# A change to a kernel

A Trainium2 kernel in Tile. Each change is traced through the code before it is run; then its result is given, and at the end why.

## The inputs

From the reference program:

~~~python
D_MODEL = 1024
BATCH = 1
SEQ = 256
DEPTH = 1
DEC_BATCH = 1
DEC_SEQ = 2048
PAST_LEN = 512
GRID_W = 64
EXPAND = 2
D_MIX = EXPAND * D_MODEL
D_SSD = D_MIX // 2
D_CONF = D_MIX - D_SSD
SSD_HEAD_DIM = 64
SSD_HEADS = D_SSD // SSD_HEAD_DIM
SSD_GROUPS = 2
HEADS_PER_GROUP = SSD_HEADS // SSD_GROUPS
D_STATE = 128
SSD_CONV_W = 5
SSD_CONV_CH = D_SSD + 2 * SSD_GROUPS * D_STATE
CHUNK = 128
N_DIR = 2
CONF_CONV_W = 31
EPS = 1e-6
I_Z = D_SSD
I_XBC = I_Z + SSD_CONV_CH
I_DT = I_XBC + N_DIR * SSD_HEADS
I_GA = I_DT + D_CONF
I_GB = I_GA + D_CONF
IN_COLS = I_GB + D_CONF
kernel_name = "hybrid_ssd_conformer_diffusion_step"
_drawn_inputs = setup_inputs
def setup_inputs(seed: int = 0) -> dict:
    key = jax.random.key(seed)
    ks = jax.random.split(key, 24)
    f32 = jnp.float32
    nrm = lambda k, shape, s: jax.random.normal(k, shape, f32) * s
    dt0 = jnp.exp(jax.random.uniform(ks[12], (DEPTH, N_DIR, SSD_HEADS), f32,
                                     np.log(1e-3).astype(np.float32), np.log(1e-1).astype(np.float32)))
    return {
        "x_prompt": nrm(ks[0], (BATCH, SEQ, D_MODEL), 1.0),
        "x_sample": nrm(ks[1], (DEC_BATCH, DEC_SEQ, D_MODEL), 1.0),
        "state_ssd": nrm(ks[2], (DEC_BATCH, DEPTH, N_DIR, SSD_HEADS, SSD_HEAD_DIM, D_STATE), 0.1),
        "c": nrm(ks[3], (DEC_BATCH, D_MODEL), 1.0),
        "c_ctx": nrm(ks[4], (D_MODEL,), 1.0),
        "w_mod": nrm(ks[5], (DEPTH, D_MODEL, 3 * D_MODEL), 0.2 * D_MODEL ** -0.5),
        "b_mod": nrm(ks[6], (DEPTH, 3 * D_MODEL), 0.02),
        "g_pre": 1.0 + nrm(ks[7], (DEPTH, D_MODEL), 0.1),
        "g_post": 1.0 + nrm(ks[8], (DEPTH, D_MODEL), 0.1),
        "w_in": nrm(ks[9], (DEPTH, D_MODEL, IN_COLS), D_MODEL ** -0.5),
        "ssd_conv_w": nrm(ks[10], (DEPTH, SSD_CONV_W, SSD_CONV_CH), SSD_CONV_W ** -0.5),
        "ssd_conv_b": nrm(ks[11], (DEPTH, SSD_CONV_CH), 0.01),
        "ssd_a_log": jnp.log(jax.random.uniform(ks[13], (DEPTH, N_DIR, SSD_HEADS), f32, 1.0, 16.0)),
        "ssd_dt_bias": dt0 + jnp.log(-jnp.expm1(-dt0)),
        "ssd_d": 1.0 + nrm(ks[14], (DEPTH, SSD_HEADS), 0.1),
        "ssd_norm_g": 1.0 + nrm(ks[15], (DEPTH, D_SSD), 0.1),
        "conf_conv_w": nrm(ks[16], (DEPTH, CONF_CONV_W, D_CONF), CONF_CONV_W ** -0.5),
        "conf_conv_b": nrm(ks[17], (DEPTH, D_CONF), 0.01),
        "conf_ln_g": 1.0 + nrm(ks[18], (DEPTH, D_CONF), 0.1),
        "conf_ln_b": nrm(ks[19], (DEPTH, D_CONF), 0.01),
        "w_out": nrm(ks[20], (DEPTH, D_MIX, D_MODEL), D_MIX ** -0.5),
    }
def setup_inputs(seed=0):
    import zlib
    import numpy as np
    out = dict(_drawn_inputs(seed))
    spreads = {}
    factors = {'state_ssd': 8.0,
     'g_post': 5.111,
     'ssd_conv_b': 3.146,
     'ssd_d': 7.882,
     'ssd_norm_g': 5.106,
     'conf_conv_b': 8.0,
     'conf_ln_g': 8.0,
     'conf_ln_b': 64.0}
    for name, (base, spread) in spreads.items():
        noise = np.random.default_rng([zlib.crc32(name.encode()), seed]).standard_normal(out[name].shape)
        drawn = base * np.exp(spread * noise) if base else spread * noise
        out[name] = __import__('jax').numpy.asarray(drawn.astype(out[name].dtype))
    for name, factor in factors.items():
        out[name] = (out[name] * factor).astype(out[name].dtype)
    return out
~~~

## The kernel

This version passes the check below. Parts that the changes do not touch are left out, as marked.

~~~python
from contextlib import ExitStack
import concourse.bass as bass
import concourse.tile as tile
from concourse import mybir
from concourse.masks import make_identity
from concourse._compat import with_exitstack
F32 = mybir.dt.float32
F32R = mybir.dt.float32r
BF16 = mybir.dt.bfloat16
AF = mybir.ActivationFunctionType
ALU = mybir.AluOpType
MUL, ADD, SUB, MAX, MIN = ALU.mult, ALU.add, ALU.subtract, ALU.max, ALU.min
PSUM = bass.MemoryType.PSUM
DRAM = bass.MemoryType.DRAM
P = 128
D = 1024
KT = D // P
NH = 16
HD = 64
NT = 18
NCTX = 2
LAT = 2048
EPS = 1e-6
HT = (10, 8)
TOK = (0, 256, 768, 1280, 1792)
BNS = (256, 512, 512, 512, 512)
ORDER = ((1, 2, 0), (3, 4))
SLOT = (0, 1, 2, 2, 1)
RAWO = (2, 260, 772, 130, 642)
NF = 3
PREP = 16
Z0, XBC0, DT0, GA0, GB0, GS0 = 0, 1024, 2560, 2592, 3616, 4640
WCOL = [c + j * 128 for c, n in ((XBC0, 12), (GA0, 8), (GB0, 8), (Z0, 8), (GS0, 8)) for j in range(n)]
NCT = 12
N1 = 1280
N2 = 1152
# ... lines 37 to 43 stand in the diff
    steps, x, y = [], 0, 0
    for _ in range(na + nb):
        if y * na >= x * nb and x < na or y >= nb:
            steps.append(a)
            x += 1
        else:
            steps.append(b)
            y += 1
    return steps
def take(gen, n):
    for _ in range(n):
        yield next(gen, None)
class InOrder:
    def __init__(self, tc, eng):
        self._tc, self._eng, self.on = tc, eng, False
    def here(self, name, *a, **k):
        return self._tc.keep_in_program_order(getattr(self._eng, name)(*a, **k))
    def __getattr__(self, name):
        f = getattr(self._eng, name)
        if not self.on:
            return f
        return lambda *a, **k: self._tc.keep_in_program_order(f(*a, **k))
@with_exitstack
# ... lines 67 to 74 stand in the diff
    def bank(tag, name):
        return psp.tile([P, 512], F32, tag=tag, name=name, bufs=3 if tag == "mm" else 5)
    def dram(name, shape):
        return drp.tile(shape, F32, tag=name, name=name)
    XB = [dram(f"xb{h}", [NCT * P, n]) for h, n in ((0, N1), (1, N2))]
    HALO = dram("halo", [NCT, P, 130])
    ZS = [dram(f"zs{h}", [D, HT[h] * P]) for h in range(2)]
    GL = [dram(f"gl{j}", [P, NT * P]) for j in range(KT)]
    GS = [dram(f"gs{h}", [D, HT[h] * P]) for h in range(2)]
    CV = dram("cv", [D, NT * P])
    YP = [dram(f"yp{i}", [P, D]) for i in range(NT)]
    ST = [dram(f"st{i}", [P, D]) for i in range(NT)]
    LT = [dram(f"lt{h}", [HT[h] * 32, P]) for h in range(2)]
    EL = [dram(f"el{h}", [HT[h] * 32, P]) for h in range(2)]
    GGD = dram("ggd", [2, D])
    WHD = [dram(f"whd{t}", [P, D]) for t in range(len(WCOL))]
    WLD = [dram(f"wld{t}", [P, D]) for t in range(len(WCOL))]
    def xb_slice(i, c0, n):
        h = 0 if i < 9 else 1
        off = i * P if i < 2 else (258 + (i - 2) * P if i < 9 else (i - 9) * P)
        return XB[h][c0 * P:(c0 + n) * P, off:off + P].rearrange("(c p) t -> p c t", p=P)
    def place(i):
        return (0, i) if i < HT[0] else (1, i - HT[0])
    def chan_slice(buf, i):
        h, il = place(i)
        return buf[h][:, il * P:(il + 1) * P].rearrange("(c p) t -> p c t", p=P)
# ... lines 101 to 107 stand in the diff
    DMA.dma_start(cv, cols)
    nhalf = const.tile([P, 1], F32, name="nhalf")
    G.memset(nhalf, -0.5)
    ones = const.tile([P, P], F32, name="ones")
    G.memset(ones, 1.0)
    eTb = const.tile([P, NT, NH], F32, name="eTb")
    S1 = const.tile([P, 2, KT], F32, name="S1")
    SH = const.tile([P, 2, KT], F32, name="SH")
    b3 = lambda t: t.rearrange("p (h c) -> p h c", c=HD)
    bh = lambda t: t.unsqueeze(2).to_broadcast([P, 8, HD])
    def rstd_of(pool, ms, name):
        r = pool.tile([P, 1], F32, tag="rstd", name=name, bufs=4)
        G.tensor_tensor(r, ms, nhalf, ALU.pow)
        return r
    def decay_rows(dst, i, d):
        h, il = place(i)
        r0 = il * 32 + d * NH
        for j in range(2):
            src = EL[h][r0:r0 + NH, :].rearrange("(q j) l -> j q l", j=2)[j]
            DMA.dma_start(dst[j * HD:(j + 1) * HD], src.partition_broadcast(HD))
    def state_out(d, Ssrc, out):
        for g in range(2):
            ps = bank("ss", f"so{d}{g}")
            for c in range(4):
                T.transpose(ps[:, c * P:(c + 1) * P], Ssrc[g][:, c * P:(c + 1) * P], ident)
            so = out(f"son{d}{g}")
            S.copy(so, ps)
            DMA.dma_start(new_state[d, g * 8:(g + 1) * 8].rearrange("(c h) p n -> (h p) c n", h=2),
                          so.rearrange("p (c n) -> p c n", n=P))
    def state_in(d, Sdst, st):
        DMA.dma_start(st, state0[d].rearrange("(c h) p n -> (h p) c n", h=2))
        for g in range(2):
            ps = bank("ss", f"si{d}{g}")
            for c in range(4):
                T.transpose(ps[:, c * P:(c + 1) * P], st[:, 4 * g + c, :], ident)
            S.copy(Sdst[g], ps)
    ph_h = ExitStack()
    wp = ph_h.enter_context(tc.tile_pool(name="wp", bufs=1, side="right"))
    evp = ph_h.enter_context(tc.tile_pool(name="evp", bufs=1, side="right"))
    ph_b = [ExitStack() for _ in range(3)]
    hps = [None] * 3
    for b in (2, 1, 0):
        hps[b] = ph_b[b].enter_context(tc.tile_pool(name=f"hp{b}", bufs=1, side="right"))
    ph_a = ExitStack()
    pa = ph_a.enter_context(tc.tile_pool(name="pa", bufs=1))
    ph_c = ExitStack()
    cp = ph_c.enter_context(tc.tile_pool(name="cp", bufs=1, side="right"))
    def ev(name):
        return evp.tile([P, 512], F32, tag="ev", name=name, bufs=3)
    def big(name):
        return cp.tile([P, D], F32, tag="x4", name=name, bufs=3)
    def slab(name):
# ... lines 160 to 166 stand in the diff
    cfb2 = pa.tile([P, 8], F32, name="cfb2")
# ... lines 168 to 174 stand in the diff
    WB = pa.tile([P, NT, 32], F32, name="WB")
    WS = pa.tile([P, NT, 32], F32, name="WS")
    Sf = [pa.tile([P, 512], F32, name=f"Sf{g}") for g in range(2)]
    csl = cv[:, C_C:C_C + 16].rearrange("p (a k) -> p a k", k=8)
    S.activation(sc, csl, AF.Tanh, scale=0.5)
    V.tensor_scalar(sc, sc, 0.5, 0.5, MUL, ADD)
    V.tensor_tensor(sc, sc, csl, MUL)
    xin = {}
    def load_x(b):
# ... lines 184 to 229 stand in the diff
        hh = hps[SLOT[b]].tile([P, KT, BN], F32R, tag="a", name=f"hh{b}")
        hl = hps[SLOT[b]].tile([P, KT, BN], F32R, tag="b", name=f"hl{b}")
        out[b] = (hh, hl)
        a = 1 if b == 0 else 0
        rs = []
        ts = {}
        def load_t(k):
# ... lines 237 to 259 stand in the diff
        pr = bank("ss", f"pr{b}")
        for t in range(nt):
# ... lines 262 to 279 stand in the diff
    def dt_block(b, hb):
        o, BN = TOK[b], BNS[b]
        nt = BN // P
        hh, hl = hb[b]
        pd = bank("ss", f"pd{b}")
        for k in range(KT):
            w = wdt[:, k * 64:k * 64 + P]
            T.matmul(pd[:, :BN], w, hh[:, k, :], start=(k == 0), stop=False)
            T.matmul(pd[:, :BN], w, hl[:, k, :], start=False, stop=(k == KT - 1))
            if k % 2:
                yield
        d4 = ev(f"d4_{b}")
        S.copy(d4[:, :BN], pd[:, :BN])
        yield
        yield
        pt = bank("ss", f"pdt{b}")
        for t in range(nt):
            T.transpose(pt[:, t * P:(t + 1) * P], d4[:, t * P:(t + 1) * P], ident)
        t0 = place(o // P)[1]
# ... lines 299 to 305 stand in the diff
        flat = lambda w: w.bitcast(F32).rearrange("p k n -> p (k n)")
        if half:
# ... lines 308 to 321 stand in the diff
        cs = [XBC0 + ct * P for ct in range(NCT)]
        for j in range(8):
# ... lines 324 to 332 stand in the diff
        wh, wl = w
        hh, hl = h
        BN = hh.shape[2]
        for k in range(KT):
            T.matmul(ps[:, :BN], wh[:, k, :], hh[:, k, :], start=(k == 0), stop=False)
            T.matmul(ps[:, :BN], wh[:, k, :], hl[:, k, :], start=False, stop=False)
            T.matmul(ps[:, :BN], wl[:, k, :], hh[:, k, :], start=False, stop=(k == KT - 1))
            yield
    def dt_post(half):
        n = HT[half]
        sl = slice(half * HT[0], half * HT[0] + n)
        tb = pa.tile([P, D], F32, tag="xT", name=f"dtb{half}", bufs=1)
        dt = pa.tile([P, 512], F32, tag="yo", name=f"dtv{half}", bufs=1)[:, 0:n * 32].rearrange("p (i h) -> p i h", h=32)
# ... lines 346 to 350 left out
        V.tensor_tensor(v, v, rw[:, 0:32].unsqueeze(1).to_broadcast([P, n, 32]), ADD)
        V.scalar_tensor_tensor(e, v, -1.0, v, MUL, MAX)
        S.activation(e, e, AF.Exp, scale=-1.0)
        yield
        V.tensor_scalar(s, e, 2.0, None, ADD)
# ... lines 356 to 359 left out
        for m in (13, 11, 9, 7, 5, 3):
            V.scalar_tensor_tensor(q, q, 1.0 / m, s2, ADD, MUL)
        V.scalar_tensor_tensor(q, q, 1.0, s, ADD, MUL)
        V.tensor_scalar(dt, v, 0.0, None, MAX)
        V.scalar_tensor_tensor(dt, q, 2.0, dt, MUL, ADD)
# ... lines 365 to 368 left out
        V.tensor_scalar(e, v, 20.0, 0.0, ADD, MIN)
        V.tensor_tensor(ld, ld, e, ADD)
        V.tensor_tensor(la, dt, nega.unsqueeze(1).to_broadcast([P, n, 32]), MUL)
        yield
        pc = bank("ss", f"pc{half}")
        pt = bank("ss", f"pt{half}")
        tri = pa.tile([P, 512], F32, tag="sb", name=f"tri{half}", bufs=1)[:, 0:2 * P].rearrange("p (d l) -> p d l", d=2)
        for d in range(2):
            sg = 1 - 2 * d
            G.affine_select(tri[:, d, :], ones, pattern=[[sg, P]], compare_op=ALU.is_ge, fill=0.0, base=0,
                            channel_multiplier=-sg)
        for d in range(2):
            mat = tri[:, d, :]
            T.matmul(pc[:, d * n * NH:(d + 1) * n * NH], mat, la[:, :, d * NH:(d + 1) * NH], start=True, stop=True)
        T.matmul(pt[:, 0:n * 32], ones, la, start=True, stop=True)
# ... lines 384 to 389 left out
        V.tensor_tensor(e, ld, tot, ADD)
# ... lines 391 to 395 left out
        for a in range(-(-n // 4)):
            w = min(4, n - 4 * a) * 32
            pl = bank("ss", f"pl{half}{a}")
            T.transpose(pl[:w, 0:P], lcf[:, a * P:a * P + w], ident)
            lr = ev(f"lr{half}{a}")
# ... lines 401 to 405 left out
    def xbc_unit(half, ct, hb, tails):
        w = next_w()
        raw = slab(f"raw{half}_{ct}")
        if half == 0:
            G.memset(raw[:, 0:2], 0.0)
            G.memset(raw[:, 258:260], 0.0)
        else:
            DMA.dma_start(raw[:, 0:130], HALO[ct])
            G.memset(raw[:, 1154:1156], 0.0)
        for b in ORDER[half]:
            ps = bank("mm", f"xp{half}_{ct}_{b}")
            yield from mm_cm(ps, w, hb[b])
            S.copy(raw[:, RAWO[b]:RAWO[b] + BNS[b]], ps[:, 0:BNS[b]])
        tails.append(conv5(half, ct, raw))
    def conv5(half, ct, raw):
        n = N1 if half == 0 else N2
        a = slab(f"cva{half}_{ct}")
        S.activation(a[:, :n], raw[:, 0:n], AF.Identity, bias=cwh[:, C_CONVB + ct:C_CONVB + ct + 1],
                     scale=cwh[:, ct * 5:ct * 5 + 1])
# ... lines 425 to 427 left out
        for t in range(1, 5):
            V.scalar_tensor_tensor(a[:, :n], raw[:, t:t + n], cwh[:, ct * 5 + t:ct * 5 + t + 1], a[:, :n], MUL, ADD)
# ... lines 430 to 432 left out
        V.scalar_tensor_tensor(a[:, :n], raw[:, :n], 1.0, a[:, :n], ADD, MUL)
        DMA.dma_start(XB[half][ct * P:(ct + 1) * P, :], a[:, :n])
        yield
    def xbc_phase(half, first, hb, prep, tails, dtp):
        def tail_step():
            if tails and next(tails[0], 0) == 0:
                tails.pop(0)
                if tails:
                    next(tails[0], 0)
        nb = len(ORDER[half])
        dts = []
        for b in range(nb):
            s = 0
            dts.append(dt_block(ORDER[half][b], hb))
            for u in first:
                for _ in range(8):
                    s += 1
                    if half == 0 and b == 0 and u is not first[-1]:
                        continue
                    next(u)
                    if b < nb - 1 and s * PREP // (8 * NF) > (s - 1) * PREP // (8 * NF):
                        next(prep[b], None)
                    if s > 10 and s % 2 and dts:
                        next(dts[0], None)
            if b < nb - 1:
                for _ in prep[b]:
                    pass
                for _ in dts.pop(0):
                    pass
        for u in first:
            next(u, None)
        tail_step()
        dtp = chain([dts.pop(0), dtp])
        m = 0
        for _ in chain(xbc_unit(half, ct, hb, tails) for ct in range(NF, NCT)):
# ... lines 468 to 470 left out
            if m % 8 == 4:
                next(dtp, None)
        while tails:
            tail_step()
            next(dtp, None)
        for _ in dtp:
            pass
    gl_done = set()
    def gab_unit(half, j, hb):
# ... lines 480 to 482 left out
        for b in ORDER[half]:
            BN, o = BNS[b], TOK[b]
# ... lines 485 to 494 left out
    def silu_unit(half, c0, dst, j, hb, order=None):
        w = next_w()
        for b in order or ORDER[half]:
            BN, o = BNS[b], TOK[b] - half * HT[0] * P
# ... lines 499 to 504 left out
    def gate_rows():
# ... lines 506 to 518 left out
        for a in range(2):
            for n in range(2):
                ps = bank("ss", f"gp{a}{n}")
                cs = slice(n * 512, (n + 1) * 512)
                T.matmul(ps[0:1, :], ones[:, 0:1], acc[a][:, cs], start=True, stop=True)
                o = big(f"gr{a}{n}")[0:1, :512]
                V.tensor_tensor(o, ps[0:1, :], br[0][:, cs], ADD)
# ... lines 526 to 528 left out
    def ctx_conv(j, tile):
        g = tile(f"cg{j}")
        G.memset(g[:, 0:15], 0.0)
        G.memset(g[:, 271:286], 0.0)
# ... lines 533 to 535 left out
        w0 = C_CONFW + j * CW
        V.here("tensor_scalar", acc, g[:, 0:256], cv[:, w0:w0 + 1], cfb2[:, j:j + 1], MUL, ADD)
        for t in range(1, CW):
            V.here("scalar_tensor_tensor", acc, g[:, t:t + 256], cv[:, w0 + t:w0 + t + 1], acc, MUL, ADD)
# ... lines 540 to 546 left out
    def lat_load(j, lp):
# ... lines 548 to 550 left out
        for a in range(4):
            rs = slice(a * 32, (a + 1) * 32)
            src = bass.AP(tensor=wconv.tensor, offset=(j * 4 + a) * 64 * 32, ap=[[32, 32], [1, 1024]])
            DMA.dma_start(kd[rs].rearrange("p r g -> p (r g)"), src)
            DMA.dma_start(x[rs], GL[j][:, 256:].rearrange("(g a) (r w) -> a r g w", a=4, w=64)[a])
    def lat_conv(j, lp, cbb, more):
        if j not in lat_in:
            lat_load(j, lp)
        kd, x = lat_in.pop(j)
        yield
        kt = lp.tile([P, 32, 32], F32, tag="kt", name=f"kt{j}", bufs=1)
        S.copy(kt[:, :, ::-1].rearrange("p g r -> p r g"), kd)
# ... lines 563 to 566 left out
        for h in range(2):
            ps = {a: bank("ss", f"cp{j}_{a}") for a in (2 * h, 2 * h + 1)}
            for q in range(8):
                for u in range(4):
                    for a in ps:
                        rs = slice(a * 32, (a + 1) * 32)
                        T.matmul(ps[a][u * 32:(u + 1) * 32, q * 64:(q + 1) * 64], kt[rs, u * 8 + q, :], x[rs, u * 8 + q, :],
                                 start=True, stop=True)
            yield
            for a in ps:
                V.scalar_tensor_tensor(vt[:, a::4, :], ps[a].rearrange("p (c w) -> p c w", w=64), 0.5,
                                       cbb[:, j, a::4].unsqueeze(2).to_broadcast([P, 8, 64]), MUL, ADD)
            yield
        for u in range(4):
            c0 = j * P + u * 32
            DMA.dma_start(CV[c0:c0 + 32, 256:].rearrange("c (r w) -> r c w", w=64), vt[u * 32:(u + 1) * 32])
    def pass_a(i):
        half, il = place(i)
        xT = pa.tile([P, 8, P], F32, tag="xT", name=f"xT{i}", bufs=1)
        DMA.dma_start(xT, xb_slice(i, 0, 8))
        bc = pa.tile([P, 4, P], F32, tag="bc", name=f"bc{i}", bufs=2)
        DMA.dma_start(bc, xb_slice(i, 8, 4))
        el = {}
        if i != 0:
            for g in range(2):
                el[g] = pa.tile([P, 4, P], F32, tag=f"el{g}", name=f"el{i}{g}", bufs=1)
        E = {}
        def load_lb(g, hq):
            for d in range(2):
                lb = pa.tile([P, 4, P], F32, tag=f"lb{d}", name=f"lb{i}{g}{hq}{d}", bufs=4)
                r0 = il * 32 + d * NH + g * 8 + hq * 4
                S.dma_start(lb.rearrange("p h l -> p (h l)"),
                              LT[half][r0:r0 + 4, :].rearrange("h l -> (h l)").partition_broadcast(P))
                E[g, hq, d] = lb
        def mask(g, hq):
            if i != 0:
                q = 2 * hq
                for j in range(2):
                    rs = slice(j * HD, (j + 1) * HD)
                    S.activation(el[g][rs, q:q + 2, :], E[g, hq, 0][rs, j::2, :], AF.Exp)
            for d in range(2):
                sg = 1 - 2 * d
                G.affine_select(E[g, hq, d], E[g, hq, d], pattern=[[0, 4], [sg, P]], compare_op=ALU.is_ge, fill=NEG,
                                base=0, channel_multiplier=-sg)
        def decay(g, hq):
            for d in range(2):
                lb = E[g, hq, d]
                c = d * NH + g * 8 + hq * 4
                for h in range(4):
                    S.activation(lb[:, h, :], lb[:, h, :], AF.Exp, bias=WB[:, i, c + h:c + h + 1])
        def mix(g, hq):
            a = E[g, hq, 0]
            V.tensor_tensor(a, a, E[g, hq, 1], ADD)
            V.tensor_tensor(a, a, cb[:, g, :].unsqueeze(1).to_broadcast([P, 4, P]), MUL)
        xt, px, py, pst, po = {}, {}, {}, {}, {}
        def x_in(g):
            px[g] = bank("ss", f"px{i}{g}")
            for c in range(4):
                T.transpose(px[g][:, c * P:(c + 1) * P], xT[:, 4 * g + c, :], ident)
        def x_out(g):
            xt[g] = pa.tile([P, 512], F32, tag="xt", name=f"xt{i}{g}", bufs=2)
            S.copy(xt[g], px[g])
        xw = {}
        def weigh(g, d):
            w = pa.tile([P, 512], F32, tag="xw", name=f"xw{i}{g}{d}", bufs=1)
            wh = pa.tile([P, 512], F32R, tag="xwh", name=f"xwh{i}{g}{d}", bufs=2)
            wl = pa.tile([P, 512], F32R, tag="xwl", name=f"xwl{i}{g}{d}", bufs=2)
            c = d * NH + g * 8
            V.tensor_tensor(b3(w), b3(xt[g]), bh(WS[:, i, c:c + 8]), MUL)
            S.copy(wh, w)
            V.tensor_tensor(wl, w, wh.bitcast(F32), SUB)
            xw[g, d] = wh, wl
        def diag(g, hq):
            if hq == 0:
                py[g] = bank("ss", f"py{i}{g}")
            for t in range(4):
                h = hq * 4 + t
                j, q = h % 2, h // 2
                T.matmul(py[g][j * HD:(j + 1) * HD, q * P:(q + 1) * P], xt[g][:, h * HD:(h + 1) * HD],
                         E[g, hq, 0][:, t, :], start=True, stop=True)
        def off(g):
            if i != 0:
                po[g] = bank("ss", f"po{i}{g}")
                for q in range(4):
                    T.matmul(po[g][:, q * P:(q + 1) * P], Sf[g][:, q * P:(q + 1) * P], bc[:, 2 + g, :],
                             start=True, stop=True)
        def state(g, d):
            pst[g, d] = bank("ss", f"pst{i}{g}{d}")
            wh, wl = xw[g, d]
            T.matmul(pst[g, d], bth[:, g, :], wh, start=True, stop=False)
            T.matmul(pst[g, d], bth[:, g, :], wl, start=False, stop=False)
            T.matmul(pst[g, d], btl[:, g, :], wh, start=False, stop=True)
        def carry(g):
            if i != 0:
                V.tensor_tensor(b3(Sf[g]), b3(Sf[g]), bh(eTf[:, i, g * 8:(g + 1) * 8]), MUL)
                w = pa.tile([P, 4, P], F32, tag="yo", name=f"yo{i}{g}", bufs=1)
                V.tensor_tensor(w, po[g].rearrange("p (q l) -> p q l", l=P), el[g], MUL)
                po[g] = w
                V.tensor_tensor(Sf[g], Sf[g], pst[g, 0], ADD)
            else:
                V.tensor_copy(Sf[g], pst[g, 0])
        def keep(g):
            sb = pa.tile([P, 512], F32, tag="sb", name=f"sb{i}{g}", bufs=1)
            S.copy(sb, pst[g, 1])
            DMA.dma_start(ST[i][:, g * 512:(g + 1) * 512], sb)
        yg = {}
# ... lines 673 to 679 stand in the diff
            if i != 0:
                V.tensor_tensor(y, y, po[g], ADD)
            DMA.dma_start(YP[i][:, g * 512:(g + 1) * 512], y.rearrange("p q l -> p (q l)"))
        yield
        load_lb(0, 0)
        yield
        pb = bank("ss", f"pb{i}")
        for g in range(2):
            T.transpose(pb[:, g * P:(g + 1) * P], bc[:, g, :], ident)
        for g in range(2):
            T.matmul(pb[:, (2 + g) * P:(3 + g) * P], bc[:, g, :], bc[:, 2 + g, :], start=True, stop=True)
        x_in(0)
        mask(0, 0)
        load_lb(0, 1)
        yield
        bth = pa.tile([P, 2, P], F32R, tag="bth", name=f"bth{i}", bufs=1)
        btl = pa.tile([P, 2, P], F32R, tag="btl", name=f"btl{i}", bufs=1)
        cb = pa.tile([P, 2, P], F32, tag="cb", name=f"cb{i}", bufs=1)
        pb3 = pb[:, 0:256].rearrange("p (g n) -> p g n", n=P)
        S.copy(bth, pb3)
        V.tensor_tensor(btl, pb3, bth.bitcast(F32), SUB)
        S.copy(cb, pb[:, 256:512].rearrange("p (g l) -> p g l", l=P))
# ... lines 702 to 747 left out
        if i == NCTX - 1:
            state_out(0, Sf, lambda n: pa.tile([P, 512], F32, tag="yo", name=n, bufs=1))
            state_in(0, Sf, big("sti0").rearrange("p (q n) -> p q n", n=P))
            yield
    def scan(tiles):
        gens = [pass_a(i) for i in tiles]
        live, t = [], 0
        while gens or live:
            if gens and t % 7 == 0:
                live.append(gens.pop(0))
            for g in list(live):
                if next(g, 0) == 0:
# ... lines 760 to 762 left out
    def interleave(blocks, side, n):
        done = 0
        total = len(side)
        for a, _ in enumerate(blocks):
            want = min(total, -(-total * (a + 1) // n))
            while done < want:
                next(side[done], None)
                done += 1
        while done < total:
            next(side[done], None)
            done += 1
    def chain(gens):
        for g in gens:
            yield from g
    def run(gen):
        for _ in gen:
            pass
    def post(half, nb):
# ... lines 781 to 811 stand in the diff
    V.tensor_copy(wd4[:, :, 0, :], wdr)
    V.tensor_tensor(wd4[:, :, 1, :], wdr, wd4[:, :, 0, :].bitcast(F32), SUB)
    xbc_phase(0, first, hb, [hprep(2, hb), hprep(0, hb)], tails, dt_post(0))
    extra = chain([gate_rows()] + [ctx_conv(j, big) for j in range(4)])
    interleave(post(0, 6), merge(scan(range(9)), 68, extra, 9 + 4 * 13), 90 * 8)
    last = [silu_unit(0, GS0, GS, j, hb, (2, 1, 0)) for j in (6, 7)]
    prep = hprep(3, hb)
    s = 0
    for b in range(3):
        for u in last:
            for _ in range(8):
                next(u)
                if b > 0:
                    s += 1
                    if s % 2 == 0:
                        next(prep, None)
    for u in last:
        run(u)
    run(prep)
    tails = []
    first = [xbc_unit(1, ct, hb, tails) for ct in range(NF)]
    xbc_phase(1, first, hb, [hprep(4, hb)], tails, dt_post(1))
# ... lines 834 to 838 left out
    for u in range(4):
        DMA.dma_start(cbb[u * 32:(u + 1) * 32],
                      conf_b.rearrange("(j u n) -> u j n", u=4, n=32)[u].partition_broadcast(32))
    blocks = post(1, 5)
    cg = lambda name: lp.tile([P, D], F32, tag="cg", name=name, bufs=2)
# ... lines 844 to 846 left out
    run(take(blocks, 24))
    interleave(take(blocks, 24), [sc_] * 4, 24)
    interleave(take(blocks, 344), merge(sc_, 63, extra, 8 * 6 + 4 * 13), 344)
    run(sc_)
    run(extra)
# ... lines 852 to 855 left out
    gap(wo1, 192)
    p0 = ph_1.enter_context(tc.tile_pool(name="p0", bufs=1))
    WH, WL = {}, {}
    wst = {}
    def wo_load(k, pool):
        WL[k] = pool.tile([P, D], F32R, name=f"wol{k}", tag=f"wol{k}")
        WH[k] = pool.tile([P, D], F32R, name=f"woh{k}", tag=f"woh{k}")
        if k < 9:
            wst[k] = p0.tile([P, D], F32, tag=("yh", "yl")[k % 2], name=f"wst{k}", bufs=2)
        else:
            tag = ("gg", "xr", "o", "o")[k % 4]
            wst[k] = p3.tile([P, D], F32, tag=tag, name=f"wst{k}", bufs=2 if tag == "o" else 1)
        DMA.dma_start(wst[k], w_out[k * P:(k + 1) * P, :])
    def wo_split(k):
        wl, wh, wr = WL[k], WH[k], wst.pop(k)
        if k < 8:
            g = cv[:, C_NORMG + k:C_NORMG + k + 1]
            S.activation(wh, wr, AF.Copy, scale=g)
            V.scalar_tensor_tensor(wl, wr, g, wh.bitcast(F32), MUL, SUB)
        else:
            S.copy(wh, wr)
            V.tensor_tensor(wl, wr, wh.bitcast(F32), SUB)
    y8 = lambda t: t.rearrange("p (q l) -> p q l", l=P)
    Sb = [p0.tile([P, 512], F32, name=f"Sb{g}") for g in range(2)]
    def sum8(out, t, v):
        V.tensor_tensor(t, v[:, 0:4, :], v[:, 4:8, :], ADD)
        V.tensor_tensor(t[:, 0:2, :], t[:, 0:2, :], t[:, 2:4, :], ADD)
        V.tensor_tensor(out, t[:, 0, :], t[:, 1, :], ADD)
        return out
    sl = {}
    def ssd_load(i):
        first = i == NCTX - 1
        t = sl[i] = {}
        if not first:
            t["ct"] = p1.tile([P, 2, P], F32, tag="ct", name=f"ct{i}", bufs=1)
            DMA.dma_start(t["ct"], xb_slice(i, 10, 2))
            t["el"] = p1.tile([P, 8, P], F32, tag="el", name=f"elb{i}", bufs=1)
            decay_rows(t["el"], i, 1)
# ... lines 894 to 897 left out
    def st_load(i):
        sl[i]["st"] = p1.tile([P, D], F32, tag="st", name=f"stl{i}", bufs=1)
        DMA.dma_start(sl[i]["st"], ST[i])
    def state_mm(i):
        if i != NCTX - 1:
            sl[i]["po"] = [bank("ss", f"qo{i}{g}") for g in range(2)]
            for g, po in enumerate(sl[i]["po"]):
                for q in range(4):
                    T.matmul(po[:, q * P:(q + 1) * P], Sb[g][:, q * P:(q + 1) * P], sl[i]["ct"][:, g, :],
                             start=True, stop=True)
    def state_decay(i, g):
        if i != NCTX - 1:
            for h in range(8):
                cs = slice(h * HD, (h + 1) * HD)
                S.activation(Sb[g][:, cs], Sb[g][:, cs], AF.Copy, scale=eTb[:, i, 8 * g + h:8 * g + h + 1])
    def state_add(i):
        for g in range(2):
# ... lines 915 to 917 left out
            else:
                V.tensor_tensor(Sb[g], Sb[g], sg, ADD)
    def y_state(i):
        if i != NCTX - 1:
            el, y = sl[i]["el"], sl[i]["y"]
            for g, po in enumerate(sl[i]["po"]):
                gs = slice(4 * g, 4 * g + 4)
                V.tensor_tensor(el[:, gs, :], el[:, gs, :], y8(po), MUL)
            V.tensor_tensor(y, y, el, ADD)
    def y_gate(i):
        y, z = sl[i]["y"], sl[i]["z"]
        V.tensor_tensor(y, y, z, MUL)
        S.activation(z, y, AF.Square)
# ... lines 931 to 934 left out
    rows8 = lambda t: t.unsqueeze(1).to_broadcast([P, 8, P])
    def ssd_scale(i, y, pb):
        V.tensor_tensor(y, y, rows8(pb[:, 0:P]), MUL)
    def norms(i, yz, nq):
        pm = bank("ss", f"pm{i}")
        src = [(c, e, t[1]) for c, e, t in ((0, 4.0 * EPS, yz), (1, EPS, nq)) if t]
        for c, e, t in src:
            T.matmul(pm[:, c:c + 1], t, ones[:, 0:1], start=True, stop=True)
        rs = []
        for c, e, t in src:
            ms = p1.tile([P, 1], F32, tag=f"ms{c}", name=f"yms{i}{c}", bufs=2)
            V.tensor_scalar(ms, pm[:, c:c + 1], 1.0 / D, e, MUL, ADD)
            rs.append((c, rstd_of(p1, ms, f"yr{i}{c}")))
        return rs
    def spread(i, rs):
        pb = bank("ss", f"pn{i}")
        for c, r in rs:
            T.matmul(pb[:, c * P:(c + 1) * P], r.to_broadcast([P, P]), ident, start=True, stop=True)
        return pb
    def hl(pool, tag, bufs, i, y):
        yh = pool.tile([P, 8, P], F32R, tag=tag + "h", name=f"{tag}h{i}", bufs=bufs)
        yl = pool.tile([P, 8, P], F32R, tag=tag + "l", name=f"{tag}l{i}", bufs=bufs)
        S.copy(yh, y)
# ... lines 958 to 965 left out
    p1 = ph_1.enter_context(tc.tile_pool(name="p1", bufs=1))
# ... lines 967 to 981 left out
        T.matmul(mean, ones, t, start=True, stop=True)
# ... lines 983 to 996 left out
    def conf_silu(n, v):
        for k in range(8):
            S.activation(v[:, k, :], n[:, k, :], AF.Silu, bias=cv[:, C_LNB + k:C_LNB + k + 1],
                         scale=cv[:, C_LNG + k:C_LNG + k + 1])
# ... lines 1001 to 1010 left out
    def finish_squares(i):
# ... lines 1012 to 1014 left out
        ms = p3.tile([P, 2], F32, tag="ms2", name=f"oms{i}", bufs=2)
# ... lines 1016 to 1018 left out
    def finish_power(i):
        x, o, ms = fin[i]
# ... lines 1021 to 1097 left out
    p3 = ph_1.enter_context(tc.tile_pool(name="p3", bufs=1))
# ... lines 1099 to 1105 left out
    V.on = S.on = T.on = True
# ... lines 1107 to 1154 left out
    for a, i in enumerate(order[1:], 1):
# ... lines 1156 to 1166 left out
        if nxt is not None:
            state_add(nxt)
            pb = spread(nxt, rs)
        if nx2 is not None:
# ... lines 1171 to 1174 left out
        if nx2 is not None:
            state_mm(nx2)
        if nxt is not None:
# ... lines 1178 to 1184 left out
        if nx2 is not None:
            mean = conf_mean(nx2, t)
        if nxt is not None:
# ... lines 1188 to 1192 left out
        if a + 2 == NT:
            state_out(1, Sb, lambda n: p1.tile([P, D], F32, tag="z", name=n, bufs=2)[:, 0:512])
        if nx2 is not None:
# ... lines 1196 to 1199 left out
        if nxt is not None:
            conf_gate(v, gs)
        if nx2 is not None:
# ... lines 1203 to 1207 left out
        if nx2 is not None:
# ... lines 1209 to 1224 left out
    V.on = S.on = T.on = False
    ph_1.close()
_SHAPES = [((NCTX * P, D), "float32"), ((LAT, D), "float32"), ((2, NH, HD, P), "float32")]
def kernel(**inputs):
    import numpy as np
    import concourse.bacc as _bacc
    from concourse.bass_utils import run_bass_kernel_spmd as _run
    a = {k: np.asarray(v) for k, v in inputs.items()}
    chan = lambda v, n: v.reshape(n, P).T
    cols = np.concatenate(
        [
            a["ssd_conv_w"][0].T.reshape(NCT, P, 5).transpose(1, 0, 2).reshape(P, NCT * 5),
            chan(a["ssd_conv_b"][0], NCT),
            chan(a["g_pre"][0], 8),
            chan(a["ssd_norm_g"][0], 8),
            chan(a["conf_ln_g"][0], 8),
            chan(a["conf_ln_b"][0], 8),
            a["conf_conv_w"][0].T.reshape(8, P, CW).transpose(1, 0, 2).reshape(P, 8 * CW),
            chan(a["conf_conv_b"][0], 8),
            chan(a["c"][0], 8),
# ... lines 1245 to 1250 stand in the diff
    wpad = np.zeros((D, 64), a["conf_conv_w"].dtype)
    wpad[:, 16:16 + CW] = a["conf_conv_w"][0].T
    wconv = wpad.reshape(8, 32, 4, 64).transpose(0, 2, 3, 1)
    xa = np.concatenate([a["x_prompt"][0], a["x_sample"][0]], axis=0)
    part = lambda c, n: a["w_in"][0][:, c:c + n].reshape(KT, P, n).transpose(1, 0, 2).reshape(P, KT * n)
    arrays = {
# ... lines 1257 to 1263 stand in the diff
        "bg_row": a["b_mod"][:, 2 * D:],
        "state0": a["state_ssd"][0, 0],
        "w_mod": a["w_mod"][0],
        "w_dt": part(DT0, 32),
        "w_in": np.concatenate([part(c, P) for c in WCOL], axis=0),
        "w_out": a["w_out"][0],
    }
    arrays = {f"in_{k}": np.ascontiguousarray(v) for k, v in arrays.items()}
    nc = _bacc.Bacc("TRN2", target_bir_lowering=False, num_devices=1, dynamic_dma_scratch_size=512)
    args = [nc.dram_tensor(k, v.shape, mybir.dt.from_np(v.dtype), kind="ExternalInput").ap() for k, v in arrays.items()]
    for i, (shape, dtype) in enumerate(_SHAPES):
        args.append(nc.dram_tensor(f"out_{i}", shape, mybir.dt.from_np(np.dtype(dtype)), kind="ExternalOutput").ap())
    with tile.TileContext(nc, schedule_with_timeline_sim=True) as tc:
        backbone_kernel(tc, *args)
    r = _run(nc, [arrays], core_ids=[0])
    o = [r.results[0][f"out_{i}"] for i in range(3)]
    return o[0].reshape(1, NCTX * P, D), o[1].reshape(1, LAT, D), o[2].reshape(1, 1, 2, NH, HD, P)
~~~

## The check

Each version is built for the chip and then run in the instruction-level simulator with its race detector on. The run must end, and the outputs must be finite and agree with the reference within bounds. A version can fail by a data race, a semaphore race, a deadlock, NaN or inf, wrong values, a read of memory that it has not written, or a refusal by the build. The simulator fills memory that was never written with NaN and refuses most reads of bytes that still belong to an earlier tile. Tile gives a tile its slot at its first write; tiles of one tag take their slots in the order in which the code first writes them, while other ready work may be reordered; a deadlock over slots is found when the kernel is built.

## Change 1, to the kernel above

~~~diff
--- before.py
+++ after.py
@@ -37,7 +37,7 @@
 CW = 31
 C_CONVW, C_CONVB, C_GPRE, C_NORMG, C_LNG, C_LNB = 0, 60, 72, 80, 88, 96
 C_CONFW, C_CONFB, C_C, C_BSH, C_BSC = 104, 352, 360, 376, 384
-NCOL = 392
+C_D, NCOL = 392, 400
 NEG = -1.0e30
 LN_FLOOR = 2.0611536181902037e-09
 def merge(a, na, b, nb):
@@ -67,8 +67,8 @@
 def backbone_kernel(ctx, tc, xa, xt_in, cols, rows, wconv, conf_b, gp_row, bg_row, state0, w_mod, w_dt, w_in, w_out,
                     y_ctx, y_lat, new_state):
     nc = tc.nc
-    G, DMA = nc.gpsimd, nc.sync
-    V, S, T = (InOrder(tc, e) for e in (nc.vector, nc.scalar, nc.tensor))
+    G = nc.gpsimd
+    V, S, T, DMA = (InOrder(tc, e) for e in (nc.vector, nc.scalar, nc.tensor, nc.sync))
     const = ctx.enter_context(tc.tile_pool(name="const", bufs=1))
     psp = ctx.enter_context(tc.tile_pool(name="psum", bufs=1, space=PSUM))
     drp = ctx.enter_context(tc.tile_pool(name="dram", bufs=1, space=DRAM))
@@ -101,7 +101,7 @@
     gaps = iter(range(9))
     def gap(pool, n):
         pool.tile([P, n // 4], F32, name=f"gap{next(gaps)}")
-    gap(const, 96)
+    gap(const, 64)
     ident = const.tile([P, P], F32, name="ident")
     make_identity(nc, ident)
     cv = const.tile([P, NCOL], F32, name="cv")
@@ -160,7 +160,6 @@
         return cp.tile([P, 1284], F32, tag="c5", name=name, bufs=5)
     sc = pa.tile([P, 2, 8], F32, name="sc")
     rw = pa.tile([P, 64], F32, name="rw")
-    dcol = pa.tile([P, 8], F32, name="dcol")
     nega = pa.tile([P, 32], F32, name="nega")
     cwh = pa.tile([P, 72], F32, name="cwh")
     V.tensor_scalar(cwh, cv[:, 0:72], 0.5, None, MUL)
@@ -168,7 +167,7 @@
     V.tensor_scalar(cfb2, cv[:, C_CONFB:C_CONFB + 8], 2.0, None, MUL)
     wdr = pa.tile([P, KT, 32], F32, name="wdr")
     eTf = pa.tile([P, NT, NH], F32, name="eTf")
-    gap(pa, 32)
+    gap(pa, 64)
     wdt = pa.tile([P, KT * 64 + 64], F32R, name="wdt")
     G.memset(wdt[:, KT * 64:].bitcast(F32), 0.0)
     DT = pa.tile([P, HT[0], 32], F32, name="DT")
@@ -184,46 +183,50 @@
         for i in range(TOK[b] // P, (TOK[b] + BNS[b]) // P):
             xin[i] = cp.tile([P, D], F32, tag="x4", name=f"xin{i}", bufs=3)
             DMA.dma_start(xin[i], xa[i * P:(i + 1) * P, :])
-    def modulation(h):
-        mp = bank("mm", f"mp{h}")
-        for k in range(KT):
-            if h == 1 and k in (4, 5):
-                wm = None
-                if k == 4:
-                    wm = pa.tile([P, 2, 512], F32, tag="xT", name=f"wm{h}_{k}", bufs=1)
-            elif h == 1 and k > 5:
-                wm = cp.tile([P, 2, 512], F32, tag="x4", name=f"wm{h}_{k}", bufs=3)
-            else:
-                w = 2 if h else 4
-                if k % w == 0:
-                    wms = hps[0 if h else 2].tile([P, w, 2, 512], F32, tag="ab"[k // w], name=f"wm{h}_{k}")
-                wm = wms[:, k % w]
-            src = w_mod[k * P:(k + 1) * P, 0:2 * D].rearrange("p (s c) -> p s c", s=2)[:, :, h * 512:(h + 1) * 512]
-            if wm is None:
-                wm = [pa.tile([P, 512], F32, tag=f"el{e}", name=f"wm{h}_{k}{e}", bufs=1) for e in range(2)]
-                for e in range(2):
-                    DMA.dma_start(wm[e], src[:, e])
-            else:
-                DMA.dma_start(wm, src)
-                wm = [wm[:, e] for e in range(2)]
-            for s in range(4):
-                T.matmul(mp[32 * s:32 * s + 2, 0:256], sc[:, :, k], wm[s // 2][:, s % 2 * 256:s % 2 * 256 + 256],
-                         start=(k == 0), stop=(k == KT - 1))
-            yield
+    wms, mps = {}, {}
+    def mod_load(h, k):
+        if h == 1 and k > 5:
+            t = cp.tile([P, 2, 512], F32, tag="x4", name=f"wm{h}_{k}", bufs=3)
+        elif h == 1 and k == 5:
+            t = None
+        elif h == 1 and k == 4:
+            t = pa.tile([P, 2, 512], F32, tag="xT", name=f"wm{h}_{k}", bufs=1)
+        else:
+            w = 2 if h else 4
+            if k % w == 0:
+                wms[h] = hps[0 if h else 2].tile([P, w, 2, 512], F32, tag="ab"[k // w], name=f"wm{h}_{k}")
+            t = wms[h][:, k % w]
+        src = w_mod[k * P:(k + 1) * P, 0:2 * D].rearrange("p (s c) -> p s c", s=2)[:, :, h * 512:(h + 1) * 512]
+        if t is None:
+            t = [pa.tile([P, 512], F32, tag=f"el{e}", name=f"wm{h}_{k}{e}", bufs=1) for e in range(2)]
+            for e in range(2):
+                DMA.dma_start(t[e], src[:, e])
+        else:
+            DMA.dma_start(t, src)
+            t = [t[:, e] for e in range(2)]
+        mps[h, k] = t
+    def mod_mm(h, k):
+        if k == 0:
+            mps[h] = bank("mm", f"mp{h}")
+        wm, mp = mps.pop((h, k)), mps[h]
+        for s in range(4):
+            T.matmul(mp[32 * s:32 * s + 2, 0:256], sc[:, :, k], wm[s // 2][:, s % 2 * 256:s % 2 * 256 + 256],
+                     start=(k == 0), stop=(k == KT - 1))
+    def mod_end(h):
+        mp = mps.pop(h)
         mc = bank("ss", f"mc{h}")
         mr = slab(f"mr{h}")
         for s in range(4):
-            (V.tensor_copy if s % 2 else S.copy)(mr[0:2, s * 256:(s + 1) * 256], mp[32 * s:32 * s + 2, 0:256])
-            for q in range(2):
-                c = 2 * s + q
-                T.transpose(mc[:, 2 * c:2 * c + 2], mr[0:2, c * P:(c + 1) * P], ident[0:2, 0:2])
+            (V.tensor_copy if h and s % 2 else S.copy)(mr[0:2, s * 256:(s + 1) * 256], mp[32 * s:32 * s + 2, 0:256])
+        for c in range(8):
+            T.transpose(mc[:, 2 * c:2 * c + 2], mr[0:2, c * P:(c + 1) * P], ident[0:2, 0:2])
         m = mc[:, 0:16].rearrange("p (s k a) -> p s a k", s=2, k=4)
         ks = slice(4 * h, 4 * h + 4)
         bc4 = lambda c: cv[:, c + 4 * h:c + 4 * h + 4].unsqueeze(1).to_broadcast([P, 2, 4])
         V.scalar_tensor_tensor(S1[:, :, ks], m[:, 1], 1.0, bc4(C_BSC), ADD, ADD)
         V.tensor_tensor(S1[:, :, ks], S1[:, :, ks], bc4(C_GPRE), MUL)
         V.tensor_tensor(SH[:, :, ks], m[:, 0], bc4(C_BSH), ADD)
-        yield
+    anchor = []
     def hprep(b, out):
         o, BN = TOK[b], BNS[b]
         nt = BN // P
@@ -237,23 +240,29 @@
             ts[k] = pa.tile([P, 512], F32, tag=f"lb{k % 2}", name=f"ht{b}_{k}", bufs=4)[:, :BN]
             DMA.dma_start(ts[k], xt_in[k * P:(k + 1) * P, o:o + BN])
         if b == 1:
-            pms = [bank("ss", f"pms{t}") for t in range(nt)]
             for k in range(KT):
                 load_t(k)
-                sq = ev(f"sq{k}")[:, :BN]
-                S.activation(sq, ts[k], AF.Square)
-                for t in range(nt):
-                    T.matmul(pms[t][:, 0:1], sq[:, t * P:(t + 1) * P], ones[:, 0:1], start=(k == 0), stop=(k == KT - 1))
+            yield
+            sq = ev("sq0")[:, :BN]
+            S.activation(sq, ts[0], AF.Square)
+            for k in range(1, KT):
+                s1 = ev(f"sq{k}")[:, :BN]
+                S.activation(s1, ts[k], AF.Square)
+                V.tensor_tensor(sq, sq, s1, ADD)
+            pms = bank("ss", "pms")
+            for t in range(nt):
+                T.matmul(pms[:, t:t + 1], sq[:, t * P:(t + 1) * P], ones[:, 0:1], start=True, stop=True)
         else:
             load_x(b)
         for t in range(nt):
             i = o // P + t
             ms = evp.tile([P, 1], F32, tag="ms", name=f"ms{i}", bufs=4)
             if b == 1:
-                V.tensor_scalar(ms, pms[t][:, 0:1], 1.0 / D, EPS, MUL, ADD)
+                V.tensor_scalar(ms, pms[:, t:t + 1], 1.0 / D, EPS, MUL, ADD)
             else:
                 xt = xin.pop(i)
-                S.activation(xt, xt, AF.Square, accum_out=ms)
+                with tc.issue_after(anchor[0].ins):
+                    S.activation(xt, xt, AF.Square, accum_out=ms)
                 V.tensor_scalar(ms, ms, 1.0 / D, EPS, MUL, ADD)
             rs.append(rstd_of(evp, ms, f"xr{i}"))
         yield
@@ -262,18 +271,29 @@
             T.matmul(pr[:, t * P:(t + 1) * P], rs[t].to_broadcast([P, P]), ident, start=True, stop=True)
         def split(k):
             t = ts.pop(k)
-            S.copy(hh[:, k, :], t)
+            c = S.copy(hh[:, k, :], t)
+            if b == 1 and k == 5:
+                anchor.append(c)
             V.tensor_tensor(hl[:, k, :], t, hh[:, k, :].bitcast(F32), SUB)
+        def scaled(k):
+            V.tensor_tensor(ts[k], ts[k], pr[:, :BN], MUL)
+        def modulated(k):
+            S.activation(ts[k], ts[k], AF.Identity, bias=SH[:, a, k:k + 1], scale=S1[:, a, k:k + 1])
+        if b == 1:
+            for k in range(KT):
+                scaled(k)
+            yield
+            for k in range(KT):
+                modulated(k)
+                split(k)
+                yield
+            return
         for k in range(KT):
-            if b != 1:
-                load_t(k)
-            t = ts[k]
-            V.tensor_tensor(t, t, pr[:, :BN], MUL)
-            S.activation(t, t, AF.Identity, bias=SH[:, a, k:k + 1], scale=S1[:, a, k:k + 1])
-            if k > 0 and not (b == 1 and k == 4):
+            load_t(k)
+            scaled(k)
+            modulated(k)
+            if k > 0:
                 split(k - 1)
-            if b == 1 and k == 3:
-                split(k)
             yield
         split(KT - 1)
         yield
@@ -299,7 +319,7 @@
         V.tensor_reduce(DT[:, t0:t0 + nt, :], pt[:, :BN].rearrange("p (t q h) -> p t h q", t=nt, q=4)[:, :, :, 0:2],
                         mybir.AxisListType.X, ADD)
         yield
-    def load_w(half, c0):
+    def load_w(half, c0, parts=False):
         t = WCOL.index(c0)
         wl = wp.tile([P, KT, P], F32R, tag="wl", name=f"wl{c0}_{half}", bufs=3)
         wh = wp.tile([P, KT, P], F32R, tag="wh", name=f"wh{c0}_{half}", bufs=3)
@@ -308,14 +328,22 @@
             DMA.dma_start(flat(wh), WHD[t])
             DMA.dma_start(flat(wl), WLD[t])
             return wh, wl
-        for u in range(2):
-            ks = slice(4 * u, 4 * u + 4)
+        def load(u):
             wr = wp.tile([P, 4, P], F32, tag="wr", name=f"wr{c0}_{u}", bufs=2)
             DMA.dma_start(wr.rearrange("p k n -> p (k n)"), w_in[t * P:(t + 1) * P, u * 512:(u + 1) * 512])
+            return wr
+        def split(u, wr):
+            ks = slice(4 * u, 4 * u + 4)
             S.copy(wh[:, ks, :], wr)
             V.tensor_tensor(wl[:, ks, :], wr, wh[:, ks, :].bitcast(F32), SUB)
-        DMA.dma_start(WHD[t], flat(wh))
-        DMA.dma_start(WLD[t], flat(wl))
+        def store():
+            DMA.dma_start(WHD[t], flat(wh))
+            DMA.dma_start(WLD[t], flat(wl))
+        if parts:
+            return (wh, wl), load, split, store
+        for u in range(2):
+            split(u, load(u))
+        store()
         return wh, wl
     wcols = []
     for half in range(2):
@@ -324,9 +352,9 @@
             cs += [GB0 + j * P, GA0 + j * P]
         cs += [Z0 + j * P for j in range(8)] + [GS0 + j * P for j in range(8)]
         wcols += [(half, c) for c in cs]
-    wq = []
+    wq, ahead = [], [1]
     def next_w():
-        while len(wq) < 3 and wcols:
+        while len(wq) < ahead[0] and wcols:
             wq.append(load_w(*wcols.pop(0)))
         return wq.pop(0)
     def mm_cm(ps, w, h):
@@ -673,7 +701,7 @@
         def skip(g):
             yg[g] = pa.tile([P, 4, P], F32, tag="yg", name=f"yg{i}{g}", bufs=2)
             V.tensor_tensor(yg[g], xT[:, 4 * g:4 * g + 4, :],
-                            dcol[:, 4 * g:4 * g + 4].unsqueeze(2).to_broadcast([P, 4, P]), MUL)
+                            cv[:, C_D + 4 * g:C_D + 4 * g + 4].unsqueeze(2).to_broadcast([P, 4, P]), MUL)
         def close(g):
             y = yg[g]
             V.tensor_tensor(y, y, py[g].rearrange("p (q l) -> p q l", l=P), ADD)
@@ -781,31 +809,63 @@
         return chain([gab_unit(half, j, hb) for j in range(8)] + [silu_unit(half, Z0, ZS, j, hb) for j in range(8)]
                      + [silu_unit(half, GS0, GS, j, hb) for j in range(nb)])
     hb = {}
-    mod = modulation(1)
     prep = hprep(1, hb)
     tails = []
     first = [xbc_unit(0, ct, hb, tails) for ct in range(NF)]
+    w0, w1, w2 = (load_w(*wcols.pop(0), parts=True) for _ in range(3))
+    wq += [w0[0], w1[0], w2[0]]
+    V.on = S.on = T.on = DMA.on = True
     next(prep)
-    run(modulation(0))
+    for k in range(KT):
+        mod_load(0, k)
+    next(prep)
+    for k in range(KT):
+        mod_mm(0, k)
+        if k == 3:
+            next(prep)
+    r0, r1 = w0[1](0), w1[1](0)
+    for k in range(KT):
+        mod_load(1, k)
     DMA.dma_start(wdr.rearrange("p k n -> p (k n)"), w_dt)
-    for _ in range(4):
+    mod_end(0)
+    w0[2](0, r0)
+    next(prep)
+    next(first[0])
+    w1[2](0, r1)
+    next(first[1])
+    r0, r1 = w0[1](1), w1[1](1)
+    for k in range(3):
+        mod_mm(1, k)
+    for ks in ((3,), (4, 5), (6, 7)):
         next(prep)
-        next(mod)
-    next(mod)
-    for _ in range(4):
         next(first[0])
         next(first[1])
-        next(mod)
+        for k in ks:
+            mod_mm(1, k)
+    mod_end(1)
+    w0[2](1, r0)
     next(prep)
-    for _ in range(4):
-        next(prep, None)
-        next(first[0])
-        next(first[1])
+    next(first[0])
+    w1[2](1, r1)
+    next(first[1])
+    r0, r1 = w2[1](0), w2[1](1)
+    next(prep)
+    next(first[0])
+    next(first[1])
+    w2[2](0, r0)
+    next(prep)
+    next(first[0])
+    next(first[1])
+    w2[2](1, r1)
+    next(prep)
+    next(first[0])
+    next(first[1])
+    for w in (w0, w1, w2):
+        w[3]()
+    V.on = S.on = T.on = DMA.on = False
+    ahead[0] = 3
     run(prep)
     DMA.dma_start(rw, rows[0:64].partition_broadcast(P))
-    for j in range(2):
-        DMA.dma_start(dcol[j * HD:(j + 1) * HD],
-                      rows[64:80].rearrange("(q j) -> j q", j=2)[j].partition_broadcast(HD))
     S.activation(nega, rw[:, 32:64], AF.Exp)
     V.tensor_scalar(nega, nega, -1.0, None, MUL)
     wd4 = wdt[:, 0:KT * 64].rearrange("p (k q n) -> p k q n", q=2, n=32)
@@ -1245,6 +1305,7 @@
             chan(a["c_ctx"], 8),
             chan(a["b_mod"][0, :D], 8),
             chan(a["b_mod"][0, D:2 * D], 8),
+            np.repeat(a["ssd_d"][0].reshape(8, 2).T, HD, axis=0),
         ],
         axis=1,
     )
@@ -1257,7 +1318,7 @@
         "xa": xa,
         "xt": xa.T,
         "cols": cols,
-        "rows": np.concatenate([a["ssd_dt_bias"][0].reshape(-1), a["ssd_a_log"][0].reshape(-1), a["ssd_d"][0]]),
+        "rows": np.concatenate([a["ssd_dt_bias"][0].reshape(-1), a["ssd_a_log"][0].reshape(-1)]),
         "wconv": wconv,
         "conf_b": a["conf_conv_b"][0],
         "gp_row": a["g_post"],
~~~

### Trace

1. Hunks in order.
- `C_D, NCOL = 392, 400`: cv grows by 8 columns.
- `DMA` becomes an `InOrder` over `nc.sync`.
- `gap(const, 96)` becomes 64; `dcol` leaves pa; `gap(pa, 32)` becomes 64.
- `modulation` splits into `mod_load`, `mod_mm` and `mod_end` (tags a/b of hps, xT, el0/el1, x4, mm, ss, c5).
- `hprep`: block 1 sums squares on V, then matmuls the sum into one bank `pms`, then scales all tiles, then modulates and splits. Other blocks square under `issue_after(anchor[0].ins)`.
- `load_w` gains `parts`; `next_w` gains `ahead`.
- `skip` reads cv in place of dcol.
- The start-up sequence is rewritten with all four `on` flags set.
- Host side: `cols` gains eight columns, `rows` loses sixteen entries.

2. Constants. The cols offsets are 60, 72, 80, 88, 96, 104, then 104+248=352, 360 (c), 368 (c_ctx), 376, 384 and 392 for D, with 400 in all. `ssd_d.reshape(8, 2).T` is (2, 8). Repeating each row 64 times gives partition j*64+r, column q = D[2q+j]. The removed DMA put `"(q j) -> j q"`[j] on partitions j*64 onward, so the values match. `rows` now has 32+32=64 entries and `rows[0:64]` is its only printed reader. `cv` is loaded whole by `DMA.dma_start(cv, cols)`, so `skip` reads written bytes.

3. Space. `gap` takes n bytes per partition. Const: cv +32, gap -32. Pa: dcol -32, gap +32. Both pool totals are unchanged. No new SBUF tag appears.

4. Does a load of modulation weights land on live data? For h=0, w=4: k=0..3 go into hps[2] tag a and k=4..7 into tag b. For h=1, w=2: k=0,1 go to hps[0] a, k=2,3 to b, k=4 to xT, k=5 to el0/el1, k=6,7 to x4 (2 of 3). Block 1 uses SLOT[1]=1, so hh1/hl1 sit elsewhere. hh2 (hps[2]) and hh0 (hps[0]) are written from xbc_phase on, after every `mod_mm` in the code. `mps` holds both h and (h, k) as keys; these are distinct, and `mps[h]` is set at k=0 before it is read.

5. The `prep` steps. Next 1 loads ts 0..7: lb0 and lb1 take four tiles each, of 4 slots each. Next 2 does the squares. Next 3, at k==3 of `mod_mm(0, k)`, makes pr and scales all eight. Next 4 does k=0, the three-trip loop does k=1,2,3, and the four later nexts do k=4..7. `run(prep)` then meets `return`. Each tile is scaled once, modulated once and split once.
   S1/SH columns 0..3 come from `mod_end(0)`, before next 4. Columns 4..7 come from `mod_end(1)`, before the k=4 step. No coefficient is read before it is written.

6. Squares. sq0 keeps one ev slot while sq1..sq7 rotate over the other two. sq3 waits for the V add of sq1, which waits only on S squares already issued. V, S and T then form no loop: pms matmuls, V `ms`, G pow, T pr, V scaled. On T the order is pms, mod_mm(0,0..3), pr, mod_mm(0,4..7), and pr needs nothing later on T.
   In `pms`, four matmuls each use `start=True, stop=True` on their own column of one bank. The Trainium skill's PSUM page says first_mm clears bits and not data, and none of these groups accumulates, so the earlier columns survive. The old code accumulated over k and needed separate banks; that need has gone. All 8 tiles enter the sum.

7. Could the mm banks (3) block? First writes: mp0, xp0_0_1, xp0_1_1, mp1. mp0 is read out by `mod_end(0)` before `next(first[0])`, so mp1 takes the slot that mp0 leaves. At most three are live. The next mm bank belongs to first[2], after `mod_end(1)` has freed mp1. In mp, the four rows lie at partitions 0, 32, 64 and 96, separate quadrants, so their k=0 starts do not clear each other. The ss tag has pms, pr, mc0 and mc1 against 5.

8. Slabs (5): mr0, raw0, raw1, mr1, raw2, then cva0 as sixth. mr0 and mr1 end with the transposes of their `mod_end`. Before cva0, only the raws must remain. No block.

9. Weights. `load_w(*wcols.pop(0), parts=True)` runs three times and takes XBC columns 0, 1, 2, as the three `first` units pop them from wq. With `ahead` at 1 and wq at 3 then 2, nothing loads inside the ordered part. First[2] sees len 1 with `ahead[0] = 3` and loads two.
   The wr tag has 2 slots. w0/w1 part 0 load first. Their splits are issued before `r0, r1 = w0[1](1), w1[1](1)`, and the splits of part 1 before w2's loads. For these slots the sync queue thus waits only on S and V instructions earlier in the code.
   Matmuls: k=0..3 of unit 0 need `w0[2](0, r0)`, printed before `next(first[0])`; k=4 needs `w0[2](1, r0)`, printed before it as well. Unit 1 has the same shape. w2's splits precede the stores. Each unit gets 1+3+4=8 steps, ending at the yield after k=7, which fits the `continue` for all but `first[-1]` in xbc_phase.

10. Sync order as a possible cycle: eight ts, eight h=0 weights, two wr, h=1 weights (nine DMAs), wdr, two wr, two wr, six stores. h=1 tiles go into fresh slots, so they wait for no slot. Does any S/V/T step ahead of a wr reload need a later DMA? `mod_end(0)` needs h=0 loads; the first splits need the first wr pair; the k=0 step needs ts. For w2's reload, `mod_end(1)` needs h=1 loads, which are earlier in the queue. No cycle.

11. Is `anchor` filled, and usable? `c = S.copy(...)` at k==5 runs with S.on true, so c is what `keep_in_program_order` returns. That body is not printed, though `InOrder` returns its value as the call's result. The hprep(2) and hprep(0) generators first advance inside xbc_phase, after the append, so index 0 exists. The edge points from an earlier S instruction to later ones. The four xin tiles of block 2 on three x4 slots free one another after their squares, and wm1_6/wm1_7 are freed by `mod_mm(1, 7)`.

12. Names. `mod` and `modulation` have no printed user left. `wq += [...]` extends the list object that the closure holds. `wdr` is loaded before the wd4 copies, which are tracked reads. `mod_end` for h=0 uses S alone on mp; for h=1 V and S read separate quadrants, and Tile orders same-bank accesses. WHD/WLD stores follow both halves of each split and precede the half-1 loads in the code.

13. Weighing. No fault was found. The riskiest new access is the third to sixth `wr` load on a sync queue kept in order, where a split issued too late would deadlock the build. `w0[2](0, r0)` and `w1[2](0, r1)` ahead of `r0, r1 = w0[1](1), w1[1](1)`, and `w0[2](1, r0)` and `w1[2](1, r1)` ahead of `r0, r1 = w2[1](0), w2[1](1)`, close it. What remains is the return value behind `anchor[0].ins` and unseen readers of dcol. The forecast is that the version passes.

Verdict before the run: it passes the check (chance of passing: 85 in 100).

### Result

The version passed the check.

## Why change 1 passed

A near version deadlocked:

~~~text
DeadlockException: Deadlock detected!
Tile xin7_622 (needed by I-623, InstDMACopy from kernel.py::185) is waiting for a slot of tag 'x4' of pool 'cp' (bufs=3); all of that tag's slots are held by wm1_6_402, wm1_7_404, xin6_620.
Tile ht2_1_675 (needed by I-676, InstDMACopy from kernel.py::240) is waiting for a slot of tag 'lb1' of pool 'pa' (bufs=4); all of that tag's slots are held by ht1_1_272, ht1_3_276, ht1_5_280, ht1_7_284.
Tile ht2_2_684 (needed by I-685, InstDMACopy from kernel.py::240) is waiting for a slot of tag 'lb0' of pool 'pa' (bufs=4); all of that tag's slots are held by ht1_2_274, ht1_4_278, ht1_6_282, ht2_0_661.
[cut]
~~~

From that version to this one:

~~~diff
--- before.py
+++ after.py
@@ -227,4 +227,5 @@
         V.tensor_tensor(S1[:, :, ks], S1[:, :, ks], bc4(C_GPRE), MUL)
         V.tensor_tensor(SH[:, :, ks], m[:, 0], bc4(C_BSH), ADD)
+    anchor = []
     def hprep(b, out):
         o, BN = TOK[b], BNS[b]
@@ -261,5 +262,6 @@
             else:
                 xt = xin.pop(i)
-                S.here("activation", xt, xt, AF.Square, accum_out=ms)
+                with tc.issue_after(anchor[0].ins):
+                    S.activation(xt, xt, AF.Square, accum_out=ms)
                 V.tensor_scalar(ms, ms, 1.0 / D, EPS, MUL, ADD)
             rs.append(rstd_of(evp, ms, f"xr{i}"))
@@ -270,5 +272,7 @@
         def split(k):
             t = ts.pop(k)
-            S.copy(hh[:, k, :], t)
+            c = S.copy(hh[:, k, :], t)
+            if b == 1 and k == 5:
+                anchor.append(c)
             V.tensor_tensor(hl[:, k, :], t, hh[:, k, :].bitcast(F32), SUB)
         def scaled(k):
@@ -349,7 +353,7 @@
         cs += [Z0 + j * P for j in range(8)] + [GS0 + j * P for j in range(8)]
         wcols += [(half, c) for c in cs]
-    wq = []
+    wq, ahead = [], [1]
     def next_w():
-        while len(wq) < 3 and wcols:
+        while len(wq) < ahead[0] and wcols:
             wq.append(load_w(*wcols.pop(0)))
         return wq.pop(0)
@@ -809,6 +813,6 @@
     tails = []
     first = [xbc_unit(0, ct, hb, tails) for ct in range(NF)]
-    w0, w1 = (load_w(*wcols.pop(0), parts=True) for _ in range(2))
-    wq += [w0[0], w1[0]]
+    w0, w1, w2 = (load_w(*wcols.pop(0), parts=True) for _ in range(3))
+    wq += [w0[0], w1[0], w2[0]]
     V.on = S.on = T.on = DMA.on = True
     next(prep)
@@ -845,11 +849,20 @@
     w1[2](1, r1)
     next(first[1])
-    for _ in range(3):
-        next(prep)
-        next(first[0])
-        next(first[1])
-    w0[3]()
-    w1[3]()
+    r0, r1 = w2[1](0), w2[1](1)
+    next(prep)
+    next(first[0])
+    next(first[1])
+    w2[2](0, r0)
+    next(prep)
+    next(first[0])
+    next(first[1])
+    w2[2](1, r1)
+    next(prep)
+    next(first[0])
+    next(first[1])
+    for w in (w0, w1, w2):
+        w[3]()
     V.on = S.on = T.on = DMA.on = False
+    ahead[0] = 3
     run(prep)
     DMA.dma_start(rw, rows[0:64].partition_broadcast(P))
~~~

The place where it could most easily have broken is the weight queue inside the stretch where `V.on = S.on = T.on = DMA.on = True`. Tags `wh` and `wl` have `bufs=3`.

In the near version `while len(wq) < 3` starts from two entries. `next(first[0])` loads a third weight and pops one. `next(first[1])` then loads a fourth, which needs w0's slots. Its `S.copy` is kept ahead of `w0[2](1, r0)`. But w0's slots are released only after unit 0's matmuls for k=4..7, and these need that later split. S stops for ever: a cycle on every schedule, by the code's slot counts and kept order.

The message shows the stopping point, though its printed part does not name `wh` or `wl`. `ht2_0` has obtained an lb0 slot, so the k=0 tile was released, while `ht1_1` to `ht1_7` are still held. `next(first[1])` lies between the k=0 and k=1 splits, and so does `next(first[0])`, but the third weight that the latter loads still finds a free slot. `wm1_6` and `wm1_7` wait behind that on T; the listed `x4` and `lb` waits are consequences.

Here three weights are taken first and `wq, ahead = [], [1]` meets lengths 3 and 2, so nothing loads until `ahead[0] = 3`. The diff also replaces `S.here` for the squares with `tc.issue_after`; the cycle above does not run through that line. Preloading w2 alone, with the limit still 3, would likely close another cycle over the same slots (not run): the fourth weight would be written before w2 and take the third slot, and w2's kept split would then wait for w0's slots, while unit 0 still needs the k=6 and k=7 splits kept behind it.

The trace in hindsight. Step 9 decided it: "With `ahead` at 1 and wq at 3 then 2, nothing loads inside the ordered part". That is the protecting line, though the three `wh`/`wl` slots and the fourth weight were never counted.

Step 13 put the greatest risk on the `wr` reloads. These are closed as it says, but the near version, by its slot counts and kept order, stuck on the weight tiles themselves.

Step 11 rested on the unprinted body of `keep_in_program_order`; the build and run settle that its return value works there. The pass also settles the doubt about unseen readers of dcol as far as this build traces them. It says nothing about a chip.

To carry over. When a stretch of code is put under kept program order, count every tile that a prefetching helper such as `next_w` would allocate inside it. Check that no slot it needs is released only by an instruction placed later on the same ordered engine, or by one on any engine that needs an instruction placed later there, as unit 0's matmuls need the later split.
